# A change to a kernel

A Trainium2 kernel in raw Bass. Each change is traced through the code before it is run; then its result is given, and at the end why.

## The inputs

From the reference program:

~~~python
D_MODEL = 1024
BATCH = 1
SEQ = 512
DEPTH = 1
DEC_BATCH = 8
DEC_SEQ = 4
PAST_LEN = 4096
PAGE_SIZE = 128
ML_HEADS = 4
ML_DK = 128
ML_DV = 128
GLA_HEADS = 4
GLA_DK = 64
GLA_DV = 128
GLA_RANK = 16
GLA_TAU = 16.0
MIX_WIDTH = ML_HEADS * ML_DV + GLA_HEADS * GLA_DV
CHUNK = 64
N_MEM = 256
XA_HEADS = 4
XA_DH = D_MODEL // XA_HEADS
D_FF = 2816
EPS = 1e-6
IN_SIZES = (ML_HEADS * ML_DK, ML_HEADS * ML_DK, ML_HEADS * ML_DV, ML_HEADS, ML_HEADS, ML_HEADS * ML_DV,
            GLA_HEADS * GLA_DK, GLA_HEADS * GLA_DK, GLA_HEADS * GLA_DV, GLA_RANK, GLA_HEADS * GLA_DV)
D_IN = sum(IN_SIZES)
kernel_name = 'hymba_mlstm_gla_macaron_memxattn_step'
~~~

The reference program's inputs, by name, type and shape:

~~~text
x_prompt: float32 [1, 512, 1024]
x_sample: float32 [8, 4, 1024]
mem_prompt: float32 [1, 256, 1024]
cache_mem_k: float32 [1, 8, 256, 4, 256]
cache_mem_v: float32 [1, 8, 256, 4, 256]
state_mlstm_c: float32 [1, 8, 4, 128, 128]
state_mlstm_n: float32 [1, 8, 4, 128]
state_mlstm_m: float32 [1, 8, 4]
state_gla_s: float32 [1, 8, 4, 64, 128]
ffn1_norm_g: float32 [1, 1024]
ffn1_w_gate: float32 [1, 1024, 2816]
ffn1_w_up: float32 [1, 1024, 2816]
ffn1_w_down: float32 [1, 2816, 1024]
mix_norm_g: float32 [1, 1024]
w_in: float32 [1, 1024, 3608]
mlstm_b_i: float32 [1, 4]
mlstm_b_f: float32 [1, 4]
mlstm_out_g: float32 [1, 512]
gla_w_a2: float32 [1, 16, 256]
gla_b_a: float32 [1, 256]
gla_out_g: float32 [1, 512]
w_out: float32 [1, 1024, 1024]
xattn_norm_g: float32 [1, 1024]
mem_norm_g: float32 [1, 1024]
xattn_w_q: float32 [1, 1024, 1024]
xattn_w_k: float32 [1, 1024, 1024]
xattn_w_v: float32 [1, 1024, 1024]
xattn_w_o: float32 [1, 1024, 1024]
ffn2_norm_g: float32 [1, 1024]
ffn2_w_gate: float32 [1, 1024, 2816]
ffn2_w_up: float32 [1, 1024, 2816]
ffn2_w_down: float32 [1, 2816, 1024]
final_norm_g: float32 [1024]
~~~

## The kernel

This version passes the check below. Parts that the changes do not touch are left out, as marked.

~~~python
import concourse.bass as bass
from concourse import mybir
from contextlib import ExitStack
D = 1024
ND = D // 128
TP, B, TS = 512, 8, 4
NS = B * TS
T = TP + NS
HT = T // 2
FF = 2816
NF = FF // 128
H, DK, DV, GK = 4, 128, 128, 64
L = 128
NC = TP // L
MEM = 256
EPS = 1e-6
RANK = 16
LEVELS = 6
TAU = 16.0
Z_GA, Z_GATE, Z_GQ, Z_GK, Z_GV, Z_MQ, Z_MK, Z_MV, Z_MO, Z_GG, NZ = 0, 1, 2, 4, 6, 10, 14, 18, 22, 26, 30
# ... lines 21 to 26 left out
G_FFN1, G_MIX, G_XA, G_MEM, G_FFN2, G_FIN, G_ML, G_GLA, G_BA, N_GAIN = 0, 8, 16, 24, 32, 40, 48, 52, 56, 58
KV_RING = 5
LOG_EXP = "natural_log_exp_and_others"
UNIT = 1024
F32, F32R = mybir.dt.float32, mybir.dt.float32r
ALU, ACT, AX = mybir.AluOpType, mybir.ActivationFunctionType, mybir.AxisListType
def build(nc, a, o):
    ctx = ExitStack()
    with ctx:
        sems = {}
        def sem(name):
            if name not in sems:
                sems[name] = ctx.enter_context(nc.semaphore(name))
            return sems[name]
        base = (nc.sbuf_base + 63) // 64 * 64
        AT_X = base
        AT_XN = AT_X + ND * T * 4
        AT_H = AT_XN + 2 * ND * T * 4
        AT_W = AT_H + 2 * NF * T * 4
        AT_MISC = AT_W + 8 * UNIT * 4
        END = AT_MISC + 32000
        def at(name, shape, offset, dt=F32):
            size = 4
            for n in shape[1:]:
                size *= n
            assert offset + size <= END, name
            return nc.alloc_sbuf_tensor_at(name, shape, dt, offset=offset), (offset + size + 31) // 32 * 32
        x, _ = at("x", [128, ND, T], AT_X)
        xn_hi, p = at("xn_hi", [128, ND, T], AT_XN, F32R)
# ... lines 56 to 61 stand in the diff
            t_, p = at(f"raw{n}", [128, UNIT], p)
            raw.append(t_)
        for n in range(2):
            t_, p = at(f"w_hi{n}", [128, UNIT], p, F32R)
            w_hi.append(t_)
            t_, p = at(f"w_lo{n}", [128, UNIT], p, F32R)
# ... lines 68 to 71 left out
        gains, p = at("gains", [128, N_GAIN], p)
        rinv, p = at("rinv", [128, T], p)
        acc, p = at("acc", [128, T], p)
        sq, sig, hf = [], [], []
        AT_SQ = p
        for n in range(2):
            t_, p = at(f"sq{n}", [128, T], p)
            sq.append(t_)
            t_, p = at(f"sig{n}", [128, T], p)
            sig.append(t_)
            t_, p = at(f"hf{n}", [128, T], p)
# ... lines 83 to 100 left out
        for n in range(2):
            t_, p = at(f"kv_out{n}", [128, 2, 512], p)
            kv_out.append(t_)
        assert p <= AT_W
        z, p = at("z", [128, NZ, T], AT_H)
        rows, p = at("rows", [H, 8, T], p)
        R_U, R_W, R_B, R_M, R_WI, R_EM, R_WL, R_T = range(8)
# ... lines 108 to 124 stand in the diff
        kw_tok, p = at("kw_tok", [128, H, DK], p)
        gk_tok, p = at("gk_tok", [128, 2, 128], p)
        gv_tok, p = at("gv_tok", [128, H, DV], p)
        hinv = [at(f"hinv{n}", [128, 2, TP], p + n * 2 * TP * 4)[0] for n in range(2)]
        ew, p = at("ew", [128, H, L], p)
# ... lines 130 to 135 left out
        for n in range(H - 1):
            t_, p = at(f"ring{n}", [128, B, DV], p)
# ... lines 138 to 151 left out
        for n in range(2):
            t_, p = at(f"v_own{n}", [2 * NS, B, DV], p)
            v_own.append(t_)
        s_nrow, _ = at("s_nrow", [NS, DK], AT_H + NZ * T * 4 + 8 * T * 4)
        s_nrow2, _ = at("s_nrow2", [NS, DK], AT_H + NZ * T * 4 + 8 * T * 4 + 512)
        p2 = AT_H + NZ * T * 4 + 8 * T * 4 + 1024
        gk_pair, p2 = at("gk_pair", [2 * NS, 2, 128], p2)
        gv_pair, p2 = at("gv_pair", [2 * NS, 2, DV], p2)
        p2 = AT_H + Z_MK * T * 4
        q_pitch, s_pitch = NS + TS, 2 * NS + TS
# ... lines 162 to 188 stand in the diff
        yf, p = at("yf", [128, ND, T], AT_H)
        y_tok, p = at("y_tok", [128, NC + 1, D], p)
        assert p <= AT_W
        ps = ctx.enter_context(nc.psum_tensor("ps", [128, 8, 512], F32))
# ... lines 193 to 206 left out
        def level_mask(n):
            return const[:, C_LEVEL + 64 * n:C_LEVEL + 64 * n + 64]
# ... lines 209 to 214 left out
        def head(j):
            return z[:, Z_MQ + j, :] if j < H else z[:, Z_GV + j - H, :]
# ... lines 217 to 223 left out
        U_UP1, B_UP1 = 16, 5
        U_DN1, B_DN1 = U_UP1 + 2 * NF, B_UP1 + 2 * NF
        B_N2 = B_DN1 + ND
        U_IN, B_IN = U_DN1 + 3 * ND, B_N2 + 1
        U_OUT, B_OUT = U_IN + NZ, B_IN + NZ
        B_N3 = B_OUT + ND
        assert B_IN % 4 == 2
        U_XQ, B_XQ = U_OUT + ND, B_N3 + 1
        U_XO, B_XO = U_XQ + ND, B_XQ + ND
        B_N4 = B_XO + ND
        U_UP2, B_UP2 = U_XO + ND, B_N4 + 1
# ... lines 235 to 245 left out
        DN_K = [(0, 8), (8, 15), (15, 22)]
# ... lines 247 to 250 left out
        def _(sp):
            raw_ready = [sem(f"raw_ready{n}") for n in range(4)]
            lo_done = sem("lo_done")
# ... lines 254 to 256 left out
            def load(slot, src, free):
# ... lines 258 to 260 left out
                dst = raw[slot][:, 0:kts * cols].rearrange("p (k c) -> p k c", k=kts)
# ... lines 262 to 273 left out
            def load_down(n, u0):
                with sp.Fori(0, 2) as i:
                    for k in range(12):
                        lo, hi = DN_K[k % 3]
# ... lines 278 to 286 left out
            sp.wait_ge(lo_done, U_IN + 1 - 3)
# ... lines 288 to 290 left out
            sp.dma_start(gate_unit[:, :, 32:32 + H], w_in[:, :, COL_MF:COL_MF + H])\
              .then_inc(raw_ready[(U_IN + 1) % 4], 16)
# ... lines 293 to 301 left out
        def _(pool):
# ... lines 303 to 315 left out
            for n in range(4):
                pool.wait_ge(sem("evac"), (1, 2, 4, 5)[n])
                dst = (mem_k_out, mem_v_out)[n // 2][:, :, 512 * (n % 2):512 * (n % 2) + 512]
                pool.dma_start(dst, kv_out[n % 2][:, :, :]).then_inc(sem(f"kv_stored{n % 2}"), 16)
# ... lines 320 to 329 stand in the diff
            s_out = o["gla_s_s"][0].rearrange("b (p r) k v -> p (r k) b v", r=2)
            def load_state(n):
                src = c_in[n] if n < H else s_in[n - H]
                pool.dma_start(ring[n % H][:, :, :], src).then_inc(sem(f"state_in{n % H}"), 16)
            pool.wait_ge(sem("pe_unit"), U_IN + NZ)
# ... lines 335 to 368 left out
            for n in range(H + 2):
                pool.wait_ge(sem("upd_free"), n + 1)
                dst = c_out[n] if n < H else s_out[n - H]
# ... lines 372 to 381 left out
            for n in range(18):
                if n == 0:
                    pool.wait_ge(sem("ym_lo"), 8)
                    pool.wait_ge(sem("kv_stored0"), 32)
                    pool.wait_ge(sem("kv_stored1"), 32)
# ... lines 387 to 391 left out
                if n < 2:
                    src = (mem_k_out, mem_v_out)[n]
                else:
                    src = (a["cache_mem_k"], a["cache_mem_v"])[n // 10][0, (n - 2) % 8]\
                        .rearrange("(mb p) h d -> p mb (h d)", p=128)
                pool.dma_start(kv[n % KV_RING][:, :, :], src).then_inc(sem(f"kv_in{n % KV_RING}"), 16)
            for c in range(NC):
                pool.wait_ge(sem("y_copied"), c + 1)
                pool.dma_start(o["y_prompt"][0, c * L:(c + 1) * L, :], y_tok[:, c, :]).then_inc(sem("y_out"), 16)
# ... lines 401 to 404 left out
        def _(act):
            raw_ready = [sem(f"raw_ready{n}") for n in range(4)]
            pe_unit, evac = sem("pe_unit"), sem("evac")
# ... lines 408 to 412 left out
            def split(u0, i=0, per=0):
                act.wait_ge(raw_ready[u0 % 4], 16 * (u0 // 4 + 1) + i * (4 * per))
                if u0 >= 2:
                    act.wait_ge(pe_unit, i * per + (u0 - 1))
                act.activation(w_hi[u0 % 2][:, :], raw[u0 % 4][:, :], ACT.Copy).then_inc(sem("hi_done"), 1)
            def square(r, src, ready, value, i=0, per=0):
                act.wait_ge(ready, value)
                if r >= 2:
                    act.wait_ge(sem("acc_done"), i * per + (r - 1))
                act.activation(sq[r % 2][:, :], src, ACT.Square).then_inc(sem("sq_done"), 1)
            def norm_inverse(g, buf):
                act.preload_act_table_set(LOG_EXP)
                act.wait_ge(sem("norm_mm"), g + 1)
                act.activation(halves(sig[0][:, :]), pair(buf), ACT.Ln, bias=EPS, scale=1.0 / D).then_inc(evac, 1)
                act.wait_ge(evac, buf + 1)
# ... lines 428 to 439 stand in the diff
                       ("ffn2_norm_g", G_FFN2, 8), ("final_norm_g", G_FIN, 8),
                       ("mem_norm_g", G_MEM, 8), ("mlstm_out_g", G_ML, 4), ("gla_out_g", G_GLA, 4), ("gla_b_a", G_BA, 2)]
            for name, g, n in rows_of:
                src = a[name] if name == "final_norm_g" else a[name][0]
                act.dma_start(gain_rows[g:g + n, :], src.rearrange("(n p) -> n p", p=128))\
# ... lines 445 to 456 left out
            def kv_evac(n, buf, last_unit):
                act.wait_ge(pe_unit, last_unit + 1)
# ... lines 459 to 461 left out
                act.activation(kv_out[n % 2][:, 1, :], ps[:, 2 * (buf % 4) + 1, :], ACT.Copy,
                               scale=mem_r[:, 0, 1:2]).then_inc(evac, 1)
            for u in range(16):
# ... lines 465 to 475 left out
                if 1 <= u <= ND:
                    square(u - 1, x[:, u - 1, :], sem("x_made"), u)
                if u >= ND:
                    norm_hi(G_FFN1, u - ND, sem("gains_made"), 1)
            def ffn_up(n, u0, b0):
                act.preload_act_table(ACT.Sigmoid)
                with act.Fori(0, NF // 2) as i:
                    for k in range(4):
                        j = k // 2
                        if k % 2 == 0:
                            split(u0 + k + 2, i, 4)
                            act.wait_ge(evac, i * 4 + (b0 + k + 1))
                            act.activation(sig[j][:, :], sq[j][:, :], ACT.Sigmoid).then_inc(sem("sig_done"), 1)
# ... lines 489 to 509 stand in the diff
            ffn_down(U_DN1, B_DN1, 8, G_MIX)
            norm_inverse(1, B_N2)
            def level_exp(n):
                act.wait_ge(sem("lv_diff"), n)
                link(act.activation(lv_e[:, :, :], lv_e[:, :, :], ACT.Abs))
                act.activation(lv_e[:, :, :], lv_e[:, :, :], ACT.Exp, scale=-1.0 / TAU).then_inc(sem("lv_exp"), 1)
            for k in range(NZ):
                split(U_IN + k + 2)
                if k == S_DECAY:
# ... lines 519 to 521 left out
                    act.activation(lv_e[:, :, :], lv_e[:, :, :], ACT.Ln, bias=1.0).then_inc(sem("log_decay"), 1)
                if k in S_DIFF:
                    level_exp(S_DIFF.index(k) + 1)
                if k == S_SUM:
                    act.wait_ge(sem("lv_qk"), LEVELS + 1)
                    act.activation(lv_e[:, :, :], decay[:, :, :], ACT.Exp, scale=1.0 / TAU).then_inc(sem("in_exp"), 1)
                if k == S_IN:
                    act.wait_ge(sem("in_diff"), 1)
                    act.activation(lv_e[:, :, :], lv_e[:, :, :], ACT.Exp, scale=1.0 / TAU).then_inc(sem("in_exp"), 1)
# ... lines 531 to 540 left out
            act.wait_ge(evac, B_IN + NZ)
# ... lines 542 to 583 left out
            def head_squares(n):
                for j in (2 * n, 2 * n + 1):
                    if n:
                        act.wait_ge(sem("hn_mm"), j - 1)
                    act.activation(sq[j % 2][:, 0:TP], head(j)[:, 0:TP], ACT.Square).then_inc(sem("hn_sq"), 1)
            def head_inverse(n, mms, src, dst):
                act.wait_ge(sem("hn_mm"), mms)
                act.activation(dst, src, ACT.Ln, bias=EPS, scale=1.0 / DV).then_inc(sem("hn_root"), 1)
                act.wait_ge(sem("hn_root"), n + 1)
                act.activation(dst, dst, ACT.Exp, scale=-0.5).then_inc(sem("hn_inv"), 1)
# ... lines 594 to 601 left out
            act.activation(o_tok[:, :], ps[0:2 * NS, 1, 0:2 * DV], ACT.Copy).then_inc(sem("o_copied"), 1)
# ... lines 603 to 605 left out
            for n, zb in enumerate((Z_MQ, Z_GV)):
                ins = act.activation(heads_of(sq[0], n), z[:, zb:zb + H, TP:T], ACT.Square)
            ins.then_inc(sem("hn_sq"), 1)
            act.wait_ge(sem("hn_y"), 2 * H)
            head_inverse(H, 2 * H + 1, ps[:, 2, 0:2 * H * NS], sig[0][:, 0:2 * H * NS])
# ... lines 611 to 619 stand in the diff
            def exp_rows(n_mx, heads, scores, dst):
                for h in range(heads):
                    ins = act.activation(dst(h), scores(h), ACT.Exp, bias=xmx[:, h:h + 1], scale=1.0 / 16,
# ... lines 623 to 642 left out
            for b in range(B):
# ... lines 644 to 646 left out
                act.activation(kT[(b + 1) % 2][:, 0:4, :], k_banks(2 * b), ACT.Copy).then_inc(sem("kT_act"), 1)
            act.wait_ge(sem("x_max"), NC + 1)
            exp_rows(NC, 1, lambda h: ps[:, 4, 0:MEM], lambda h: prob[0][:, 0, :])
# ... lines 650 to 657 stand in the diff
            for c in range(NC + 1):
                n = L if c < NC else NS
                act.wait_ge(sem("yT_mm"), c + 1)
                q = 2 * (c % 4)
                act.activation(y_tok[0:n, c, :].rearrange("p (b f) -> p b f", b=2), ps[0:n, q:q + 2, :], ACT.Copy)\
                   .then_inc(sem("y_copied"), 1)
        @block.vector
        def _(dve):
            pe_unit, evac = sem("pe_unit"), sem("evac")
# ... lines 667 to 671 left out
            def split(u0, i=0, per=0):
                dve.wait_ge(sem("hi_done"), i * per + (u0 + 1))
                dve.tensor_tensor(w_lo[u0 % 2][:, :], raw[u0 % 4][:, :], w_hi[u0 % 2][:, :].bitcast(F32),
                                  ALU.subtract).then_inc(sem("lo_done"), 1)
            def add_square(r):
                dve.wait_ge(sem("sq_done"), r + 1)
                if r % ND == 0:
                    if r:
                        dve.wait_ge(sem("norm_inv"), r // ND)
                    dve.tensor_copy(acc[:, :], sq[r % 2][:, :]).then_inc(sem("acc_done"), 1)
                else:
# ... lines 683 to 696 stand in the diff
                dve.wait_ge(sem("memT_mm"), 2 * (d // 2) + 2)
                dve.tensor_scalar(mem_f[:, d, :], ps[:, d // 2, MEM * (d % 2):MEM * (d % 2) + MEM],
                                  gains[:, G_MEM + d:G_MEM + d + 1], None, ALU.mult).then_inc(sem("mem_f_done"), 1)
# ... lines 700 to 705 left out
            for u in range(16):
                split(u + 2)
                if u < ND:
# ... lines 709 to 711 left out
                    dve.tensor_copy(x[:, u, TP:T], ps[:, q + 1, 0:NS]).then_inc(sem("x_made"), 1)
                    if u >= 1:
                        add_square(u - 1)
                if u == ND:
                    add_square(u - 1)
                    dve.wait_ge(sem("gain_mm"), 2)
                    dve.tensor_copy(gains[:, :], ps[:, 5, 256:256 + N_GAIN]).then_inc(sem("gains_made"), 1)
# ... lines 719 to 721 left out
            dve.wait_ge(sem("norm_inv"), 1)
            def ffn_up(n, u0, b0):
                p0 = NF * n
                with dve.Fori(0, NF // 2) as i:
                    for k in range(4):
                        j = k // 2
                        if k % 2 == 0:
                            dve.wait_ge(pe_unit, i * 4 + (u0 + k + 1))
                            dve.tensor_tensor(halves(sq[j][:, :]), pair(b0 + k), halves(rinv[:, :]), ALU.mult)\
                               .then_inc(evac, 1)
                            split(u0 + k + 2, i, 4)
                        else:
# ... lines 734 to 740 left out
                            dve.wait_ge(pe_unit, i * 4 + (u0 + k + 1))
                            dve.tensor_tensor(halves(hf[j][:, :]), pair(b0 + k), halves(sig[j][:, :]), ALU.mult)\
                               .then_inc(evac, 1)
# ... lines 744 to 773 stand in the diff
            ffn_down(U_DN1, B_DN1, 8, 1, G_MIX)
            dve.wait_ge(sem("norm_inv"), 2)
            def row(r, lo=0, hi=T):
                return rows[:, r, lo:hi]
# ... lines 778 to 788 left out
            def level_diff(n):
                half = 1 << (n - 1)
                if n >= 2:
                    dve.wait_ge(sem("lv_qk"), n - 1)
                if half <= 16:
                    dst = lv_e[:, :, :].rearrange("p f t -> p (f t)").rearrange("p (b t) -> p b t", t=2 * half)
                    src = decay[:, :, :].rearrange("p f t -> p (f t)").rearrange("p (b t) -> p b t", t=2 * half)
                    dve.tensor_tensor(dst, src, src[:, :, half - 1:half].broadcast_to(list(src.shape)),
                                      ALU.subtract).then_inc(sem("lv_diff"), 1)
                else:
                    dst = lv_e[:, :, 0:TP].rearrange("p f (b t) -> p f b t", t=2 * half)
                    src = decay[:, :, 0:TP].rearrange("p f (b t) -> p f b t", t=2 * half)
                    dve.tensor_tensor(dst, src, src[:, :, :, half - 1:half].broadcast_to(list(src.shape)),
                                      ALU.subtract).then_inc(sem("lv_diff"), 1)
            def level_qk(n):
                if n >= 3:
                    dve.wait_ge(sem("lv_mm"), n - 1)
                dve.wait_ge(sem("lv_exp"), n)
# ... lines 807 to 832 stand in the diff
                    ins = dve.tensor_scalar(gla_a[0:64, :, r::2, 64:128],
                                            ps[0:64, 4 + 2 * (m % 2) + r, :].rearrange("p (c k t) -> p c k t", c=NC, k=2),
                                            GK ** -0.5, None, ALU.mult)
# ... lines 836 to 846 left out
            def into_chunk():
# ... lines 848 to 852 left out
                for n in range(2):
                    src = decay[:, n, 0:TP].rearrange("p (c t) -> p c t", c=NC)
                    dve.tensor_tensor(lv_e[:, n, 0:TP].rearrange("p (c t) -> p c t", c=NC),
                                      src[:, :, L - 1:L].broadcast_to([128, NC, L]), src, ALU.subtract)
                    src = decay[:, n, TP:T].rearrange("p (b t) -> p b t", b=B)
# ... lines 858 to 1057 left out
            for pr in range(2):
# ... lines 1059 to 1061 left out
                dve.wait_ge(sem(f"state_in{pr}"), 32)
                dve.wait_ge(sem("o_s"), pr + 1)
# ... lines 1064 to 1073 left out
            for j in range(2 * H):
                ins = gated(j, TP, T)
            link(ins)
            dve.wait_ge(sem("hn_inv"), H + 1)
            for n, zb in enumerate((Z_MQ, Z_GV)):
                ins = dve.tensor_tensor(z[:, zb:zb + H, TP:T], z[:, zb:zb + H, TP:T], heads_of(sig[0], n), ALU.mult)
# ... lines 1080 to 1097 stand in the diff
                   .then_inc(sem("x_max"), 1)
            def softmax_scale(k, pr, heads):
                dve.wait_ge(sem("x_exp"), k + 1)
# ... lines 1101 to 1143 left out
            for b in range(B):
                ins = dve.tensor_copy(p_pad[:, :, :, b, TS * b:TS * b + TS], p_rows[:, :, :, b, :])
            ins.then_inc(sem("pT_copied"), 1)
            dve.wait_ge(sem("sav_mm"), B)
            dve.tensor_copy(s_av[0:NS, :, :].rearrange("p (h e) f -> p h (e f)", h=H), ps[0:NS, 0:H, 0:256])\
               .then_inc(sem("sav_copied"), 1)
# ... lines 1150 to 1157 stand in the diff
            for d in range(ND):
                dve.scalar_tensor_tensor(out=yf[:, d, :], in0=x[:, d, :], scalar=gains[:, G_FIN + d:G_FIN + d + 1],
                                         in1=rinv[:, :], op0=ALU.mult, op1=ALU.mult).then_inc(sem("yf_done"), 1)
        @block.tensor
        def _(pe):
            pe_unit, evac, lo_done = sem("pe_unit"), sem("evac"), sem("lo_done")
            def mm(out, lhsT, rhs, start=True, stop=True):
                return pe.matmul(out, lhsT, rhs, start=start, stop=stop)
# ... lines 1166 to 1190 left out
            def norm(g, buf):
                pe.wait_ge(sem("acc_done"), 8 * (g + 1))
                if buf >= 4:
                    pe.wait_ge(evac, buf - 3)
                mm(pair(buf)[:, 0, :], ones, acc[:, 0:HT])
                mm(pair(buf)[:, 1, :], ones, acc[:, HT:T]).then_inc(sem("norm_mm"), 1)
            for u in range(16):
# ... lines 1198 to 1201 left out
                pe.wait_ge(lo_done, u + 1)
                if u < 4:
                    pe.wait_ge(sem("mem_lo_done"), 1 + u // 2)
                buf = (u // 4) % 2
                if u == 8:
                    pe.wait_ge(evac, 1)
                if u == 12:
                    pe.wait_ge(evac, 2)
                for kt in range(2):
                    k = 2 * (u % 4) + kt
                    cols = slice(512 * kt, 512 * kt + 512)
                    for mb in range(2):
                        dst, toks = ps[:, 2 * (buf % 4) + mb, :], slice(128 * mb, 128 * mb + 128)
# ... lines 1215 to 1217 left out
                ins.then_inc(pe_unit, 1)
                if u < ND:
                    transpose_x(u)
            def unit(u, buf, hi, lo, k0, nk, first, last, only=None, made=None, base_=0):
                for j in (range(nk) if only is None else (only,)):
                    wh = w_hi[u % 2][:, 128 * j:128 * j + 128]
                    wl = w_lo[u % 2][:, 128 * j:128 * j + 128]
                    for n, (w, m) in enumerate(((wh, hi), (wl, hi), (wh, lo))):
                        if made is not None and n in (0, 2):
                            pe.wait_ge(made[n // 2], base_ + j + 1)
                        for half in range(2):
                            ins = mm(ps[:, 2 * (buf % 4) + half, 0:HT], w, m[:, k0 + j, half * HT:(half + 1) * HT],
# ... lines 1230 to 1254 stand in the diff
                with pe.Fori(0, bodies) as i:
                    for k in range(4):
                        step(k, i)
            def ffn_down(n, u0, b0):
                with pe.Fori(0, 2) as i:
                    for k in range(12):
                        pe.wait_ge(lo_done, i * 12 + (u0 + k + 1))
                        if k % 3 == 0:
                            pe.wait_ge(evac, i * 4 + (b0 + k // 3 - 3))
# ... lines 1264 to 1273 stand in the diff
                for n in range(2):
                    for half in range(2):
                        ins = mm(ps[:, 4 + 2 * n + half, 0:HT], a2w[:, 128 * n:128 * n + 128],
                                 z[0:RANK, Z_GA, half * HT:(half + 1) * HT])
                ins.then_inc(sem("a2_mm"), 1)
            def level_scores(n):
                if n == 0:
                    q_, k_ = z[:, Z_GQ:Z_GQ + 2, :], z[:, Z_GK:Z_GK + 2, :]
# ... lines 1282 to 1305 stand in the diff
                        for r in range(2):
                            rr = slice(64 * r, 64 * r + 64)
                            for pr in range(2):
                                at_ = (m * 2 + pr) * NS
                                k_ = s_lv[rr, m - 1, 1, pr, :] if m else z[rr, Z_GK + pr, TP:T]
                                q_ = s_lv[rr, m - 1, 0, pr, :] if m else z[rr, Z_GQ + pr, TP:T]
                                ins = mm(ps[0:NS, 4 + r, at_:at_ + NS], k_, q_)
                ins.then_inc(sem("lv_mm"), 1)
            for k in range(2, NZ):
                pe.wait_ge(lo_done, U_IN + k + 1)
                pe.wait_ge(evac, B_IN + k - (3 if k < Z_GV else 1))
# ... lines 1317 to 1321 left out
            def chunk_first(c, n):
                t0 = c * L
                tt = slice(t0, t0 + n)
                if c == 0:
                    pe.wait_ge(sem("levels_done"), 1)
                    pe.wait_ge(sem("rows_exp"), 3)
                    pe.wait_ge(evac, B_IN + NZ)
# ... lines 1329 to 1359 left out
            for c in range(NC):
                chunk_first(c, L)
                tt = slice(c * L, c * L + L)
# ... lines 1363 to 1414 left out
            for h in range(H):
                pe.wait_ge(sem(f"state_in{h}"), 16)
                dst = ps[0:n, 0, h * DV:(h + 1) * DV]
# ... lines 1418 to 1434 left out
            def head_sum(n, dst, squares):
# ... lines 1436 to 1438 left out
                mm(dst, ones, squares).then_inc(sem("hn_mm"), 1)
            pe.wait_ge(sem("rows_filled"), 2)
            for pr in range(2):
                pe.wait_ge(sem(f"state_in{pr}"), 32)
# ... lines 1443 to 1450 left out
                for j in range(4 * pr, 4 * pr + 4):
                    head_sum(j, ps[:, 2 + j % 2, :], sq[j % 2][:, 0:TP])
            pe.wait_ge(sem("o_copied"), 1)
            for pr in range(2):
                ins = pe.transpose(ps[:, 1, 2 * n * pr:2 * n * (pr + 1)], o_tok[:, pr * DV:(pr + 1) * DV],
                                   const[0:2 * n, 0:2 * n])
# ... lines 1457 to 1464 stand in the diff
            pe.wait_ge(evac, B_XQ + ND)
            pe.wait_ge(sem("kv_in0"), 16)
            for k in range(ND):
                for mb in range(2):
                    col = MEM * (k % 2) + 128 * mb
# ... lines 1470 to 1501 left out
            def transpose_sample_k(b):
                buf = b + 2
# ... lines 1504 to 1530 left out
            for b in range(B):
                n = 10 + b
                pe.wait_ge(sem(f"kv_in{n % KV_RING}"), 16 * (n // KV_RING + 1))
                for h in range(H):
                    for mb in range(2):
                        ins = mm(ps[0:NS, h, 0:256], p_pad[:, mb, h, b, :], kv[n % KV_RING][:, mb, 256 * h:256 * h + 256],
                                 b == 0 and mb == 0, b == B - 1 and mb == 1)
                ins.then_inc(sem("sav_mm"), 1)
            pe.wait_ge(sem("sav_copied"), 1)
            for k in range(ND):
# ... lines 1541 to 1548 stand in the diff
            for c in range(NC + 1):
                n = L if c < NC else NS
# ... lines 1551 to 1567 left out
def _constants(np):
# ... lines 1569 to 1572 left out
    for n in range(LEVELS + 1):
        if n == 0:
            mask = s == t
        else:
            half = 1 << (n - 1)
            mask = (s // (2 * half) == t // (2 * half)) & (s % (2 * half) < half) & (t % (2 * half) >= half)
# ... lines 1579 to 1607 left out
~~~

## The check

Each version is built for the chip and then run in the instruction-level simulator with its race detector on. The run must end, and the outputs must be finite and agree with the reference within bounds. A version can fail by a data race, a semaphore race, a deadlock, NaN or inf, wrong values, a read of memory that it has not written, or a refusal by the build. The simulator fills memory that was never written with NaN and refuses most reads of bytes that still belong to an earlier tile. The race detector takes semaphore waits and drains, with what follows from them, as order. Queue order serves between TensorE's matmuls and transposes, except in the row-tile case below; on another engine it does not order a compute instruction's write after an earlier compute instruction's read, whatever the distance. It also counts as data races, when nothing orders them, two engines on one PSUM bank and 32-partition quadrant, reads included; two matmuls from different row tiles of one tiling mode into one bank and quadrant; and two Pool instructions in which different Q7 cores both read or both write the same 16 partitions, the cores being counted from each operand's start partition. A wait on an engine's compute instruction covers its earlier compute instructions. Most reads of SBUF or PSUM bytes last written under another tensor's name are refused, padding included.

## Change 1, to the kernel above

~~~diff
--- before.py
+++ after.py
@@ -56,6 +56,11 @@
         xn_lo, _ = at("xn_lo", [128, ND, T], p, F32R)
         h_hi, p = at("h_hi", [128, NF, T], AT_H, F32R)
         h_lo, _ = at("h_lo", [128, NF, T], p, F32R)
+        h2_hi, p = at("h2_hi", [128, NF, T], AT_XN, F32R)
+        h2_lo, p = at("h2_lo", [128, NF, T], p, F32R)
+        xn2_hi, p = at("xn2_hi", [128, ND, T], p, F32R)
+        xn2_lo, p = at("xn2_lo", [128, ND, T], p, F32R)
+        assert p <= AT_W
         raw, w_hi, w_lo = [], [], []
         p = AT_W
         for n in range(4):
@@ -108,17 +113,14 @@
         decay, p = at("decay", [128, 2, T], p)
         gla_a, p = at("gla_a", [128, NC, H, L], p)
         assert p <= AT_W
-        lv_q, lv_k = [], []
+        lv_qk = []
         p = AT_H + NZ * T * 4
         for n in range(2):
-            t_, p = at(f"lv_q{n}", [128, 2, T], p)
-            lv_q.append(t_)
-            t_, p = at(f"lv_k{n}", [128, 2, T], p)
-            lv_k.append(t_)
+            t_, p = at(f"lv_qk{n}", [128, 4, TP], p)
+            lv_qk.append(t_)
         assert p <= AT_H + NZ * T * 4 + 8 * T * 4
         lv_e, p = at("lv_e", [128, 2, T], AT_SQ)
         lv_acc, p = at("lv_acc", [128, NC, H, 64], p)
-        lv_tmp, p = at("lv_tmp", [128, NC, H, 64], p)
         assert p <= AT_SQ + 6 * T * 4
         p = AT_XN
         v_tok, p = at("v_tok", [128, H, DV], p)
@@ -162,27 +164,31 @@
         q_row, p2 = at("q_row", [128, H, B * q_pitch], p2)
         num_tok, p2 = at("num_tok", [NS, H * DV], p2)
         assert p2 <= AT_H + Z_MV * T * 4
+        y_hi, _ = at("y_hi", [128, 2 * H, T], AT_H + Z_MK * T * 4, F32R)
+        y_lo, _ = at("y_lo", [128, 2 * H, T], AT_H + NZ * T * 4, F32R)
         s_row, p2 = at("s_row", [128, 2, B * s_pitch + NS], AT_H + Z_MV * T * 4)
         o_tok, p2 = at("o_tok", [2 * NS, 2 * DV], p2)
         assert p2 <= AT_H + Z_MO * T * 4
+        xq, after_xq = at("xq", [128, ND, T], AT_H + Z_MK * T * 4)
+        kv = []
         p = AT_H
-        xq, p = at("xq", [128, ND, T], p)
-        kv = []
         for n in range(KV_RING):
-            t_, p = at(f"kv{n}", [128, 2, D], p)
+            t_, p = at(f"kv{n}", [128, 2, D], p if n != 3 else after_xq)
             kv.append(t_)
+            assert n != 2 or p + 4096 <= AT_H + Z_MK * T * 4
+        assert p <= AT_H + NZ * T * 4
         kT = []
+        p = AT_H + NZ * T * 4
         for n in range(2):
             t_, p = at(f"kT{n}", [128, ND, MEM], p)
             kT.append(t_)
-        prob, probT = [], []
-        for n in range(2):
-            t_, p = at(f"prob{n}", [128, H, MEM], p)
-            prob.append(t_)
-            t_, p = at(f"probT{n}", [128, ND, 128], p)
-            probT.append(t_)
+        p_pad, _ = at("p_pad", [128, 2, H, B, NS], p)
+        prob0, _ = at("prob0", [128, H, MEM], AT_H + 3 * 2 * D * 4)
+        probT0, p = at("probT0", [128, ND, 128], p)
+        prob1, p = at("prob1", [128, H, MEM], p)
+        probT1, p = at("probT1", [128, ND, 128], p)
+        prob, probT = [prob0, prob1], [probT0, probT1]
         q_pad, _ = at("q_pad", [128, ND, B, 32], AT_SQ)
-        p_pad, _ = at("p_pad", [128, 2, H, B, NS], AT_H + (ND * T + KV_RING * 2 * D + 2 * ND * MEM + H * MEM) * 4)
         s_av = probT[1]
         xmx, p = at("xmx", [128, 3 * H], p)
         assert p <= AT_W
@@ -320,10 +326,8 @@
             pool.wait_ge(sem("evac"), B_IN)
             pool.memset(gla_a[64:128, :, :, 0:64], 0.0).then_inc(sem("zeros_set"), 1)
             pool.wait_ge(sem("zeros_set"), 1)
-            for n in range(1, LEVELS):
-                pool.wait_ge(sem("lv_masked"), n + 1)
-                pool.tensor_tensor(lv_acc[:, :, :, :], lv_acc[:, :, :, :], lv_tmp[:, :, :, :], ALU.add)\
-                    .then_inc(sem("lv_added"), 1)
+            pool.wait_ge(sem("norm_inv"), 2)
+            pool.memset(lv_acc[:, :, :, :], 0.0).then_inc(sem("acc_zeroed"), 1)
             c_in = a["state_mlstm_c"][0].rearrange("b h k v -> h k b v")
             s_in = a["state_gla_s"][0].rearrange("b (p r) k v -> p (r k) b v", r=2)
             c_out = o["mlstm_c_s"][0].rearrange("b h k v -> h k b v")
@@ -428,12 +432,9 @@
                 act.activation(rinv[:, :], sig[0][:, :], ACT.Exp, scale=-0.5).then_inc(sem("norm_inv"), 1)
             def norm_hi(gain, d, ready, value):
                 act.wait_ge(ready, value)
-                act.activation(xn_hi[:, d, :], x[:, d, :], ACT.Copy, scale=gains[:, gain + d:gain + d + 1])\
+                dst = xn2_hi if gain == G_FFN2 else xn_hi
+                act.activation(dst[:, d, :], x[:, d, :], ACT.Copy, scale=gains[:, gain + d:gain + d + 1])\
                    .then_inc(sem("xnh_done"), 1)
-            def norm(g, gain, buf, units_done):
-                for d in range(ND):
-                    norm_hi(gain, d, pe_unit, units_done)
-                norm_inverse(g, buf)
             act.dma_start(mem_gain[:, :], a["mem_norm_g"][0].rearrange("(n p) -> n p", p=128))\
                .then_inc(sem("mem_gain_in"), 16)
             rows_of = [("ffn1_norm_g", G_FFN1, 8), ("mix_norm_g", G_MIX, 8), ("xattn_norm_g", G_XA, 8),
@@ -489,21 +490,27 @@
                         else:
                             split(u0 + k + 2, i, 4)
                             act.wait_ge(evac, i * 4 + (b0 + k + 1))
-                            act.activation(h_hi[:, bass.ds(i * 2 + j, 1), :].rearrange("p a t -> p (a t)"),
+                            act.activation((h_hi, h2_hi)[n][:, bass.ds(i * 2 + j, 1), :].rearrange("p a t -> p (a t)"),
                                            hf[j][:, :], ACT.Copy).then_inc(sem("hh_done"), 1)
+            def block_done(d, b0, r0, gain):
+                if gain is not None:
+                    norm_hi(gain, d, evac, b0 + d + 1)
+                square(r0 + d, x[:, d, :], evac, b0 + d + 1)
             def ffn_down(u0, b0, r0, gain):
                 for k in range(24):
+                    if k == 23 and gain is not None:
+                        split(u0 + k + 2)
                     if k % 3 == 2:
-                        d = k // 3
-                        square(r0 + d, x[:, d, :], evac, b0 + d + 1)
-                        if gain is not None:
-                            norm_hi(gain, d, evac, b0 + d + 1)
-                    if k < (24 if gain is not None else 22):
+                        block_done(k // 3, b0, r0, gain)
+                    if k < (23 if gain is not None else 22):
                         split(u0 + k + 2)
-            def residual(u0, b0, r0):
+            def residual(u0, b0, r0, gain):
                 for k in range(ND):
-                    square(r0 + k, x[:, k, :], evac, b0 + k + 1)
-                    split(u0 + k + 2)
+                    if k == ND - 1:
+                        split(u0 + k + 2)
+                    block_done(k, b0, r0, gain)
+                    if k < ND - 1:
+                        split(u0 + k + 2)
             act.wait_ge(sem("kv_stored0"), 32)
             act.wait_ge(sem("kv_stored1"), 32)
             ffn_up(0, U_UP1, B_UP1)
@@ -611,9 +618,9 @@
             act.wait_ge(sem("mixer_stored"), 1)
             act.wait_ge(sem("hn_y"), 2 * H + 1)
             for j in range(2 * H):
-                act.activation(xn_hi[:, j, :], head(j), ACT.Copy).then_inc(sem("ym_hi"), 1)
-            residual(U_OUT, B_OUT, 16)
-            norm(2, G_XA, B_N3, U_XQ)
+                act.activation(y_hi[:, j, :], head(j), ACT.Copy).then_inc(sem("ym_hi"), 1)
+            residual(U_OUT, B_OUT, 16, G_XA)
+            norm_inverse(2, B_N3)
             with act.Fori(0, 2) as i:
                 for k in range(4):
                     split(U_XQ + k + 2, i, 4)
@@ -650,8 +657,8 @@
             act.wait_ge(sem("savT_mm"), 1)
             act.activation(xn_hi[:, :, TP:T], ps[:, 5, 0:ND * NS].rearrange("p (k t) -> p k t", k=ND), ACT.Copy)\
                .then_inc(sem("av_hi"), 1)
-            residual(U_XO, B_XO, 24)
-            norm(3, G_FFN2, B_N4, U_UP2)
+            residual(U_XO, B_XO, 24, G_FFN2)
+            norm_inverse(3, B_N4)
             ffn_up(1, U_UP2, B_UP2)
             ffn_down(U_DN2, B_DN2, 32, None)
             norm_inverse(4, B_N5)
@@ -683,14 +690,11 @@
                     dve.wait_ge(sem("acc_done"), r)
                     dve.tensor_tensor(acc[:, :], acc[:, :], sq[r % 2][:, :], ALU.add).then_inc(sem("acc_done"), 1)
             def norm_lo(g, gain, d):
+                hi, lo = (xn2_hi, xn2_lo) if gain == G_FFN2 else (xn_hi, xn_lo)
                 dve.wait_ge(sem("xnh_done"), 8 * g + d + 1)
-                dve.scalar_tensor_tensor(out=xn_lo[:, d, :], in0=x[:, d, :], scalar=gains[:, gain + d:gain + d + 1],
-                                         in1=xn_hi[:, d, :].bitcast(F32), op0=ALU.mult, op1=ALU.subtract)\
+                dve.scalar_tensor_tensor(out=lo[:, d, :], in0=x[:, d, :], scalar=gains[:, gain + d:gain + d + 1],
+                                         in1=hi[:, d, :].bitcast(F32), op0=ALU.mult, op1=ALU.subtract)\
                    .then_inc(sem("xnl_done"), 1)
-            def norm(g, gain):
-                for d in range(ND):
-                    norm_lo(g, gain, d)
-                dve.wait_ge(sem("norm_inv"), g + 1)
             dve.wait_ge(sem("gain_mm"), 1)
             link(dve.tensor_copy(gains[:, G_MEM:G_MEM + 8], ps[:, 7, 0:8]))
             for d in range(ND):
@@ -744,30 +748,37 @@
                             split(u0 + k + 2, i, 4)
                             dve.wait_ge(sem("hh_done"), i * 2 + (p0 + j + 1))
                             fb = bass.ds(i * 2 + j, 1)
-                            dve.tensor_tensor(h_lo[:, fb, :].rearrange("p a t -> p (a t)"), hf[j][:, :],
-                                              h_hi[:, fb, :].bitcast(F32).rearrange("p a t -> p (a t)"),
+                            dve.tensor_tensor((h_lo, h2_lo)[n][:, fb, :].rearrange("p a t -> p (a t)"), hf[j][:, :],
+                                              (h_hi, h2_hi)[n][:, fb, :].bitcast(F32).rearrange("p a t -> p (a t)"),
                                               ALU.subtract).then_inc(sem("hl_done"), 1)
             def add_block(d, buf, scale):
                 dve.scalar_tensor_tensor(out=halves(x[:, d, :].rearrange("p a t -> p (a t)")), in0=pair(buf),
                                          scalar=scale, in1=halves(x[:, d, :].rearrange("p a t -> p (a t)")),
                                          op0=ALU.mult, op1=ALU.add).then_inc(evac, 1)
+            def block_lo(d, r0, g, gain):
+                if gain is not None:
+                    norm_lo(g, gain, d)
+                add_square(r0 + d)
             def ffn_down(u0, b0, r0, g, gain):
                 for k in range(24):
                     if k % 3 == 2:
                         d = k // 3
                         dve.wait_ge(pe_unit, u0 + k + 1)
                         add_block(slice(d, d + 1), b0 + d, 0.5)
-                        add_square(r0 + d)
-                        if gain is not None:
-                            norm_lo(g, gain, d)
-                    if k < (24 if gain is not None else 22):
+                        if k == 23 and gain is not None:
+                            split(u0 + k + 2)
+                        block_lo(d, r0, g, gain)
+                    if k < (23 if gain is not None else 22):
                         split(u0 + k + 2)
-            def residual(u0, b0, r0):
+            def residual(u0, b0, r0, g, gain):
                 for k in range(ND):
                     dve.wait_ge(pe_unit, u0 + k + 1)
                     add_block(slice(k, k + 1), b0 + k, 1.0)
-                    add_square(r0 + k)
-                    split(u0 + k + 2)
+                    if k == ND - 1:
+                        split(u0 + k + 2)
+                    block_lo(k, r0, g, gain)
+                    if k < ND - 1:
+                        split(u0 + k + 2)
             dve.wait_ge(sem("kv_stored0"), 32)
             dve.wait_ge(sem("kv_stored1"), 32)
             ffn_up(0, U_UP1, B_UP1)
@@ -807,26 +818,28 @@
                 if n <= 2:
                     dve.tensor_tensor(s_lv[:, n - 1, 0, :, :], z[:, Z_GQ:Z_GQ + 2, TP:T], lv_e[:, :, TP:T], ALU.mult)
                     dve.tensor_tensor(s_lv[:, n - 1, 1, :, :], z[:, Z_GK:Z_GK + 2, TP:T], lv_e[:, :, TP:T], ALU.mult)
-                dve.tensor_tensor(lv_q[n % 2][:, :, 0:TP], z[:, Z_GQ:Z_GQ + 2, 0:TP], lv_e[:, :, 0:TP], ALU.mult)
-                dve.tensor_tensor(lv_k[n % 2][:, :, 0:TP], z[:, Z_GK:Z_GK + 2, 0:TP], lv_e[:, :, 0:TP], ALU.mult)\
+                dve.tensor_tensor(lv_qk[n % 2][:, :, :].rearrange("p (a f) t -> p a f t", a=2),
+                                  z[:, Z_GQ:Z_GQ + 4, 0:TP].rearrange("p (a f) t -> p a f t", a=2),
+                                  lv_e[:, :, 0:TP].unsqueeze(1).broadcast_to([128, 2, 2, TP]), ALU.mult)\
                    .then_inc(sem("lv_qk"), 1)
             def level_masked(m):
                 dve.wait_ge(sem("lv_mm"), m + 1)
-                if m >= 2:
-                    dve.wait_ge(sem("lv_added"), m - 1)
-                for r in range(2):
-                    dst = (lv_acc if m == 0 else lv_tmp)[:, :, r::2, :]
-                    src = ps[:, 4 + 2 * (m % 2) + r, :].rearrange("p (c k t) -> p c k t", c=NC, k=2)
-                    mask = level_mask(m).unsqueeze(1).unsqueeze(1).broadcast_to([128, NC, 2, 64])
-                    ins = dve.tensor_tensor(dst, src, mask, ALU.mult)
-                ins.then_inc(sem("lv_masked"), 1)
+                if m == 0:
+                    dve.wait_ge(sem("acc_zeroed"), 1)
+                else:
+                    dve.wait_ge(sem("lv_masked"), m)
+                bank = 4 + 2 * (m % 2)
+                mask = level_mask(m).bitcast(mybir.dt.uint32).unsqueeze(1).unsqueeze(1)
+                dve.copy_predicated(lv_acc[:, :, :, :].rearrange("p c (k r) t -> p r (c k) t", r=2),
+                                    mask.broadcast_to([128, 2, 2 * NC, 64]),
+                                    ps[:, bank:bank + 2, :].rearrange("p r (q t) -> p r q t", t=64))\
+                   .then_inc(sem("lv_masked"), 1)
             def level_sum():
-                dve.wait_ge(sem("lv_added"), LEVELS - 1)
                 dve.wait_ge(sem("lv_masked"), LEVELS + 1)
                 dve.wait_ge(sem("zeros_set"), 1)
                 for lo in (0, 64):
-                    dve.tensor_tensor(gla_a[lo:lo + 64, :, :, lo:lo + 64], lv_acc[lo:lo + 64, :, :, :],
-                                      lv_tmp[lo:lo + 64, :, :, :], ALU.add)
+                    dve.tensor_scalar(gla_a[lo:lo + 64, :, :, lo:lo + 64], lv_acc[lo:lo + 64, :, :, :],
+                                      GK ** -0.5, None, ALU.mult)
                 dve.wait_ge(sem("lv_mm"), LEVELS + 2)
                 m = LEVELS + 1
                 for r in range(2):
@@ -1080,18 +1093,17 @@
             ins.then_inc(sem("hn_y"), 1)
             for j in range(2 * H):
                 dve.wait_ge(sem("ym_hi"), j + 1)
-                dve.tensor_tensor(xn_lo[:, j, :], head(j), xn_hi[:, j, :].bitcast(F32), ALU.subtract)\
+                dve.tensor_tensor(y_lo[:, j, :], head(j), y_hi[:, j, :].bitcast(F32), ALU.subtract)\
                    .then_inc(sem("ym_lo"), 1)
-            residual(U_OUT, B_OUT, 16)
-            norm(2, G_XA)
-            dve.wait_ge(sem("xnl_done"), 8 * 3)
-            dve.memset(q_pad[:, :, :, :], 0.0)
+            residual(U_OUT, B_OUT, 16, 2, G_XA)
+            dve.wait_ge(sem("norm_inv"), 3)
             with dve.Fori(0, 2) as i:
                 for k in range(4):
                     dve.wait_ge(pe_unit, i * 4 + (U_XQ + k + 1))
                     dve.tensor_tensor(halves(xq[:, bass.ds(i * 4 + k, 1), :].rearrange("p a t -> p (a t)")),
                                       pair(B_XQ + k), halves(rinv[:, :]), ALU.mult).then_inc(evac, 1)
                     split(U_XQ + k + 2, i, 4)
+            dve.memset(q_pad[:, :, :, :], 0.0)
             def softmax_max(scores, heads):
                 link(dve.tensor_reduce(xmx[:, 8:8 + heads], scores, AX.X, ALU.max))
                 dve.tensor_scalar(xmx[:, 0:heads], xmx[:, 8:8 + heads], -1.0 / 16, None, ALU.mult)\
@@ -1150,8 +1162,8 @@
             dve.wait_ge(sem("av_hi"), NC + 1)
             dve.tensor_tensor(xn_lo[:, :, TP:T], ps[:, 5, 0:ND * NS].rearrange("p (k t) -> p k t", k=ND),
                               xn_hi[:, :, TP:T].bitcast(F32), ALU.subtract).then_inc(sem("av_lo"), 1)
-            residual(U_XO, B_XO, 24)
-            norm(3, G_FFN2)
+            residual(U_XO, B_XO, 24, 3, G_FFN2)
+            dve.wait_ge(sem("norm_inv"), 4)
             ffn_up(1, U_UP2, B_UP2)
             ffn_down(U_DN2, B_DN2, 32, 4, None)
             dve.wait_ge(sem("norm_inv"), 5)
@@ -1230,25 +1242,28 @@
                                      first and j == 0 and n == 0, last and j == nk - 1 and n == 2)
                 if only is None or only == nk - 1:
                     ins.then_inc(pe_unit, 1)
-            LAG, NORM_AT = 2, 6
+            LAG, NORM_AT = 5, 6
             XN_MADE = (sem("xnh_done"), sem("xnl_done"))
-            def first_two(u0, b0, made, base_):
-                pe.wait_ge(lo_done, u0 + 2)
-                pe.wait_ge(evac, b0 - 2)
+            def first_two(u0, b0, hi, lo, made, base_):
+                pe.wait_ge(lo_done, u0 + 1)
+                pe.wait_ge(evac, b0 - 3)
                 for d in range(ND + LAG):
                     if d == NORM_AT and base_:
                         norm(base_ // 8, b0 - 1)
                     if d < ND:
-                        unit(u0, b0, xn_hi, xn_lo, 0, 8, True, True, d, made, base_)
+                        unit(u0, b0, hi, lo, 0, 8, True, True, d, made, base_)
+                    if d == LAG:
+                        pe.wait_ge(lo_done, u0 + 2)
+                        pe.wait_ge(evac, b0 - 2)
                     if d >= LAG:
-                        unit(u0 + 1, b0 + 1, xn_hi, xn_lo, 0, 8, True, True, d - LAG)
-            def blocks(u0, b0, bodies, made=None, base_=0):
+                        unit(u0 + 1, b0 + 1, hi, lo, 0, 8, True, True, d - LAG)
+            def blocks(u0, b0, bodies, hi, lo, made=None, base_=0):
                 def step(k, i=0):
                     pe.wait_ge(lo_done, i * 4 + (u0 + k + 1))
                     pe.wait_ge(evac, i * 4 + (b0 + k - 3))
-                    unit(u0 + k, b0 + k, xn_hi, xn_lo, 0, 8, True, True)
+                    unit(u0 + k, b0 + k, hi, lo, 0, 8, True, True)
                 if made is not None:
-                    first_two(u0, b0, made, base_)
+                    first_two(u0, b0, hi, lo, made, base_)
                     for k in (2, 3):
                         step(k)
                     bodies, u0, b0 = bodies - 1, u0 + 4, b0 + 4
@@ -1264,10 +1279,11 @@
                         lo, hi = DN_K[k % 3]
                         if k < 3:
                             pe.wait_ge(sem("hl_done"), NF * n + hi)
-                        unit(u0 + k, b0 + k // 3, h_hi, h_lo, lo, hi - lo, k % 3 == 0, k % 3 == 2)
-            blocks(U_UP1, B_UP1, NF // 2, XN_MADE, 0)
+                        unit(u0 + k, b0 + k // 3, (h_hi, h2_hi)[n], (h_lo, h2_lo)[n], lo, hi - lo, k % 3 == 0, k % 3 == 2)
+            pe.wait_ge(evac, B_UP1)
+            blocks(U_UP1, B_UP1, NF // 2, xn_hi, xn_lo, XN_MADE, 0)
             ffn_down(0, U_DN1, B_DN1)
-            first_two(U_IN, B_IN, XN_MADE, 8)
+            first_two(U_IN, B_IN, xn_hi, xn_lo, XN_MADE, 8)
             def decay_product():
                 pe.wait_ge(evac, B_IN + Z_GV)
                 pe.wait_ge(sem("small_in"), 16 * 6)
@@ -1282,24 +1298,24 @@
                     pe.wait_ge(evac, B_IN + Z_GV)
                     pe.wait_ge(sem("y_decay"), 1)
                 else:
-                    q_, k_ = lv_q[n % 2][:, :, :], lv_k[n % 2][:, :, :]
+                    q_, k_ = lv_qk[n % 2][:, 0:2, :], lv_qk[n % 2][:, 2:4, :]
                     pe.wait_ge(sem("lv_qk"), n)
                 if n >= 2:
                     pe.wait_ge(sem("lv_masked"), n - 1)
-                for r in range(2):
-                    rr = slice(64 * r, 64 * r + 64)
-                    bank = 4 + 2 * (n % 2) + r
-                    for c in range(NC):
-                        for pr in range(2):
-                            at_ = (c * 2 + pr) * 64
-                            if n <= LEVELS:
-                                for j in range(2):
-                                    tt = slice(c * L + 64 * j, c * L + 64 * j + 64)
+                for c in range(NC):
+                    for pr in range(2):
+                        at_ = (c * 2 + pr) * 64
+                        for j in range(2 if n <= LEVELS else 1):
+                            for r in range(2):
+                                rr = slice(64 * r, 64 * r + 64)
+                                bank = 4 + 2 * (n % 2) + r
+                                tt = slice(c * L + 64 * j, c * L + 64 * j + 64)
+                                if n <= LEVELS:
                                     ins = mm(ps[64 * j:64 * j + 64, bank, at_:at_ + 64], k_[rr, pr, tt],
                                              q_[rr, pr, tt])
-                            else:
-                                ins = mm(ps[0:64, bank, at_:at_ + 64], k_[rr, pr, c * L:c * L + 64],
-                                         q_[rr, pr, c * L + 64:c * L + 128])
+                                else:
+                                    ins = mm(ps[0:64, bank, at_:at_ + 64], k_[rr, pr, tt],
+                                             q_[rr, pr, c * L + 64:c * L + 128])
                 if n == LEVELS + 1:
                     pe.wait_ge(sem("lv_masked"), n)
                     for m in range(3):
@@ -1457,8 +1473,8 @@
             ins.then_inc(sem("o_back"), 1)
             head_sum(2 * H, ps[:, 2, 0:2 * H * NS], sq[0][:, 0:2 * H * NS])
             pe.wait_ge(sem("hn_root"), H + 1)
-            blocks(U_OUT, B_OUT, 2, (sem("ym_hi"), sem("ym_lo")), 0)
-            blocks(U_XQ, B_XQ, 2, XN_MADE, 16)
+            blocks(U_OUT, B_OUT, 2, y_hi, y_lo, (sem("ym_hi"), sem("ym_lo")), 0)
+            blocks(U_XQ, B_XQ, 2, xn_hi, xn_lo, XN_MADE, 16)
             def k_ready(n):
                 pe.wait_ge(sem("kT_act"), n)
                 pe.wait_ge(sem("kT_dve"), n)
@@ -1541,8 +1557,8 @@
                 ins = pe.transpose(ps[:, 5, NS * k:NS * k + NS], s_av[0:NS, k, :], const[0:NS, 0:NS])
             ins.then_inc(sem("savT_mm"), 1)
             pe.wait_ge(sem("av_lo"), NC + 1)
-            blocks(U_XO, B_XO, 2)
-            blocks(U_UP2, B_UP2, NF // 2, XN_MADE, 24)
+            blocks(U_XO, B_XO, 2, xn_hi, xn_lo)
+            blocks(U_UP2, B_UP2, NF // 2, xn2_hi, xn2_lo, XN_MADE, 24)
             ffn_down(1, U_DN2, B_DN2)
             norm(4, B_N5)
             pe.wait_ge(evac, B_N5 + 1)
~~~

### Trace

1. Hunks in order.
 - Adds h2_hi/h2_lo/xn2_hi/xn2_lo over AT_XN..AT_W.
 - Replaces lv_q/lv_k with two lv_qk tensors of [128,4,512] and drops lv_tmp.
 - Adds y_hi (over Z_MK) and y_lo (after z). Moves xq, kv0 to kv4, kT, prob0, probT0, prob1, probT1, p_pad and xmx.
 - Pool: the lv_acc adds become one memset with `acc_zeroed`.
 - Scalar: norm_hi may write xn2_hi and moves into `block_done`. The last split moves ahead of the last block. Residual takes a gain, ym_hi writes y_hi, and h2_hi is used for n=1.
 - Vector: the same reordering, one lv_qk product, copy_predicated masking, level_sum scaling, y_lo, and a moved q_pad memset.
 - Tensor: LAG 5, two-stage waits in first_two, `evac` B_UP1, operands passed in, level loops reordered.

2. Space. T*4 = 2176. AT_W-AT_XN = 34816 + 95744 = 130560. h2 takes 2*47872 = 95744 and xn2 takes 2*17408 = 34816, in total 130560, so `p <= AT_W` holds with equality. All sizes are multiples of 32.
 Offsets from AT_H: y_hi and xq 30464..47872; kv0-2 0..24576; prob0 24576..28672; kv3 47872..56064; kv4 56064..64256; y_lo 65280..82688; kT 65280..81664; probT0 81664..85760; prob1 ..89856; probT1 ..93952; xmx follows, below 95744. p_pad is 81664..89856. The inner assert gives 28672 <= 30464, the next 64256 <= 65280. lv_qk: 16384 <= 17408.

3. Do y_hi and y_lo destroy live data? y_hi covers MK and MV, under which q_row, num_tok, s_row and o_tok lie. Scalar writes it after `mixer_stored` 1 and `hn_y` 2H+1. Vector's last hn_y follows o_back from TensorE, whose products on those rows precede. y_lo covers exactly the rows tensor and stops at 82688, where s_nrow begins; it is written after ym_hi, thus after the stores. head(j) reads MQ and GV, outside both.

4. Do the kv loads hit live bytes? kv0-2 cover heads in GV and MQ, and kv3/kv4 cover MO and GG. Pool waits `ym_lo` 8, after all head reads and the gating. None touches y_hi, which TensorE still reads during U_OUT. kT lies over y_lo, but its first write needs transposes issued after evac B_XQ+ND. xq over y_hi is first written after pe_unit U_XQ+1, and matmuls complete in program order. p_pad covers probT0 and prob1, the same pair as in the old arithmetic (78848..87040).

5. Is xn_hi free when residual(U_OUT) writes it? At d=0 norm_hi waits evac B_OUT+1. U_OUT now reads y_hi, and the state stores are behind mixer_stored. For U_XO, TensorE still reads xn_hi while Scalar writes xn2_hi (AT_H+60928 on). That covers part of kv4, kT, p_pad, s_av and xmx. Their TensorE reads precede unit U_XO, Vector's evac waits that unit, and Scalar waits evac. h2 ends at AT_H+60928, so it never meets xn2. h2_hi's first write follows evac B_UP2+1+1, after the last U_XO product.

6. Could the reordered splits deadlock? In ffn_down at k=23, split(u0+25) waits pe_unit u0+24, which is the last down unit. Vector adds block 7 on the same count, then splits, then norm_lo(7). Scalar then waits evac b0+8, already given. Splits run u0+2..u0+24 and then u0+25, none lost. In residual at k=7 split(u0+9) waits pe_unit u0+8; it closes too.
 first_two for U_IN: lo_done U_IN+1 and evac B_IN-3, d=0..4 waiting xnh_done 9.., d=5 waiting lo_done U_IN+2 (just split) and evac B_IN-2. At d=6 norm waits acc_done 16. Scalar does norm_hi(d) then square(d), Vector norm_lo(d) then add_square(d): neither waits for the norm. Last trip d=12 gives the second pe_unit. No cycle appears.

7. Added `pe.wait_ge(evac, B_UP1)`: value 5. Scalar gives four kv evacs and the norm's, all before its ffn_up. The pool list (1,2,4,5) agrees, with 3 for the norm. All their inputs come earlier on TensorE, so the wait is met.

8. Does Vector's norm_lo read its own fresh x[d] unordered? It waits xnh_done 8g+d+1, which Scalar gives after waiting the evac of that block. Ordered through Scalar.

9. The lv_acc memset. Region AT_SQ+4352..8448: hf0 and sq1. The last reader of sq1 is add_square(15); acc_done 16, norm_mm and norm_inv 2 cover it. The previous Pool memset starts at partition 64, so its cores differ from those of a start at 0, yet `zeros_set` is waited between. Vector waits `acc_zeroed` before m=0. No bytes are read unwritten.

10. copy_predicated. Destination view r stride 64, (c k) stride 128, since c is 256 and k is 128; shape [128,2,8,64]. PSUM banks 4,5 or 6,7 viewed [2,8,64] with q=(c*2+pr); h = 2*pr+r matches. The mask is 4 bytes, one PSUM input, all at partition 0. Masks are disjoint (s==t, then one half-block pair per level), so replacing equals adding. GK**-0.5 is now applied in level_sum; since the nonzero bits of these masks select, the mask's own factor drops out. The waits `lv_masked` m order successive writes. Counts: m=0..6 give 7 = LEVELS+1. TensorE at n waits n-1, which frees pair n%2. The definition of copy_predicated's arguments is not printed.

11. lv_qk product: z rows 2..5 are GQ and GK, lv_e broadcast over a, three free dimensions as in level_diff's four-dimensional form. At n=3 it rewrites buffer 1 after lv_mm 2, which covers n=1. Rows overlay both buffers with a shifted boundary; row writes against them are in left-out lines.

12. Level matmuls now alternate r inside. Different row tiles go to bank 4+2(n%2)+r, so r=0 and r=1 never share a bank. Each is a lone start=True product, so cleared bits harm nothing. For n=7 j is only 0, slices equal the old ones.

13. q_pad memset moved after the XQ loop, with `xnl_done` 24 removed. Region AT_SQ..+8192 holds sq0, sig0, hf0 and part of sq1. The reads by add_square(22), (23) and Scalar's Exp are behind norm_inv 3, which Vector waits. The later copies into q_pad stand in left-out lines.

14. U_OUT's first_two uses buffer 0 and then 1 (B_OUT%4 = 0). Bank 1's last Vector read precedes hn_y, hence ym_hi 1; bank 2's Scalar read precedes hn_root H+1. Both are waited.

15. Nothing printed fails. The riskiest new access is Scalar's write of xn2_hi over kv4 and kT, closed by `norm_hi(gain, d, evac, b0 + d + 1)`; unprinted row writes and q_pad copies keep some doubt. The forecast is a pass.

Verdict before the run: it passes the check (chance of passing: 77 in 100).

### Result

The version passed the check. It also gave the right result on a Trainium2 chip.

## Why change 1 passed

A near version failed with a data race:

~~~text
PsumBankConflict: PSUM bank conflict (core 0): Activation READ(ps) and the earlier PE WRITE(ps) both use PSUM bank 2, partitions 0-31, and nothing orders them: the earlier instruction is PE instruction #257 and engine Activation is only synchronized with PE instructions through #252.
Prior Instruction I-3495 :  PE Matmult wait:S[xnl_done]>=1 out=[dt.float32@ps_set+1024:[[4096, 128], [1, 272]]] in=[dt.float32r@xn_lo_51_set:[[4352, 128], [1, 272]], dt.float32r@w_hi0_62_set:[[1024, 128], [1, 128]]] start_tensor_calc=False stop_tensor_calc=False tile_size=(128, 128) tile_position=(0, 0) 
[cut]
~~~

From that version to this one (the hunks that bear on the fault; 2 others are left out):

~~~diff
--- before.py
+++ after.py
@@ -1279,4 +1281,5 @@
                             pe.wait_ge(sem("hl_done"), NF * n + hi)
                         unit(u0 + k, b0 + k // 3, (h_hi, h2_hi)[n], (h_lo, h2_lo)[n], lo, hi - lo, k % 3 == 0, k % 3 == 2)
+            pe.wait_ge(evac, B_UP1)
             blocks(U_UP1, B_UP1, NF // 2, xn_hi, xn_lo, XN_MADE, 0)
             ffn_down(0, U_DN1, B_DN1)
~~~

The tightest place is the first UP1 unit. With `U_UP1, B_UP1 = 16, 5`, buffer 5 % 4 = 1 is banks 2 and 3, the same pair that the last memory group (units 12 to 15, `buf` 1) fills for Scalar's fourth `kv_evac`. That read gives evac 5, as Pool's `(1, 2, 4, 5)` shows. The change relaxes the start of `first_two` from lo_done u0 + 2 and evac b0 - 2 to u0 + 1 and b0 - 3. For UP1 that is lo_done 17 and evac 2, neither of which covers evac 5. The added `pe.wait_ge(evac, B_UP1)` waits for 5.

The near version lacks that line. Its message names a TensorE write at ps+1024, which is bank 2, with xn_lo, w_hi0 and xnl_done >= 1: the third product of unit 16. It names an unordered Activation read of bank 2, likely the last `kv_evac`, since the message does not print that instruction. In the kernel before the change, likely lo_done 18, through Scalar's split(17), gave the order; the deciding Scalar lines are left out.

The rule comes from the check and the PSUM page: two engines on one bank and quadrant must be ordered.

The trace in hindsight. Step 7 holds the deciding line and counts it rightly as 5, but asks only whether the wait can be met. It never names the bank 2 and 3 read that the line protects, nor the drop to evac 2 in `first_two`. Step 15 then puts the greatest risk at xn2_hi.

Step 5 is false in "That covers part of kv4, kT, p_pad, s_av and xmx": xn2_hi is AT_H+60928..78336 and ends before p_pad at 81664. p_pad, s_av and xmx lie under xn2_lo, which Vector writes.

Steps 10, 11 and 15 left doubts on unprinted parts (copy_predicated's arguments, row writes, q_pad copies). The simulator pass settles them for the check, and the chip gave the right result.

To carry over. When a change lets the first matmul of a stage start on an earlier semaphore count, work out which PSUM banks it writes and which count marks the last read of those banks by another engine, especially at the first use, where the usual buffer lag may not fit.
